# A change to a kernel

A Trainium2 kernel in Tile. Each change is traced through the code before it is run; then its result is given, and at the end why.

## The inputs

From the reference program:

~~~python
D_MODEL = 1024
BATCH = 1
SEQ = 512
DEPTH = 2
D_BRANCH = 512
M_HEADS = 4
M_HEAD_DIM = D_BRANCH // M_HEADS
M_CHUNK = 64
M_CONV = 4
R_BLOCKS = 8
R_BLOCK_DIM = D_BRANCH // R_BLOCKS
R_CONV = 4
R_C = 8.0
A_HEADS = 8
A_HEAD_DIM = D_BRANCH // A_HEADS
IDX_HEADS = 8
IDX_DIM = 64
TOPK_MAX = 256
Q_BLOCK = 128
ROPE_THETA = 10000.0
D_FF = 3 * D_MODEL
FFN_CONV = 3
EPS = 1e-6
IN_SPLITS = (
    2 * D_BRANCH,
    D_BRANCH,
    D_BRANCH,
    M_HEADS,
    M_HEADS,
    D_BRANCH,
    D_BRANCH,
    D_BRANCH,
    D_BRANCH,
    D_BRANCH,
    IDX_HEADS * IDX_DIM,
    IDX_DIM,
    IDX_HEADS,
    3 * D_MODEL,
)
N_IN = sum(IN_SPLITS)
CHUNK = 64
D_RWKV = D_MODEL // 2
HEAD_SIZE = 64
N_HEADS = D_RWKV // HEAD_SIZE
D_DECAY_LORA = max(32, int(round(1.8 * D_MODEL ** 0.5 / 32)) * 32)
D_AAA_LORA = max(32, int(round(1.8 * D_MODEL ** 0.5 / 32)) * 32)
D_MV_LORA = max(32, int(round(0.7 * D_MODEL ** 0.5 / 32)) * 32)
D_POOL = D_MODEL // 2
N_MOD = 6 * D_MODEL
def setup_inputs(seed=0):
    out = dict(first_inputs(seed))
    for name, value in second_inputs(seed + 1).items():
        if name != "x":
            out[name + "_2"] = value
    return out
def setup_inputs(seed=0):
    import zlib
    import numpy as np
    out = dict(_drawn_inputs(seed))
    spreads = {}
    factors = {'mlstm_conv_b': 5.5,
     'mlstm_i_bias': 64.0,
     'mlstm_norm': 5.305,
     'rglru_b_a': 44.713,
     'rglru_b_x': 23.775,
     'ffn_conv_b': 3.239,
     'norm_final': 2.729,
     'v_down_2': 2.987,
     'mu_v_2': 7.021,
     'w_up_2': 8.0,
     'a0_2': 8.0,
     'v0_2': 64.0,
     'v_up_2': 2.956,
     'k_k_2': 15.22,
     'k_a_2': 4.192,
     'lnx_g_2': 10.987,
     'lnx_b_2': 60.595,
     'pool_scale_2': 9.388,
     'norm_ffn': 4.118,
     'norm2_g_2': 3.491}
    for name, (base, spread) in spreads.items():
        noise = np.random.default_rng([zlib.crc32(name.encode()), seed]).standard_normal(out[name].shape)
        drawn = base * np.exp(spread * noise) if base else spread * noise
        out[name] = __import__('jax').numpy.asarray(drawn.astype(out[name].dtype))
    for name, factor in factors.items():
        out[name] = (out[name] * factor).astype(out[name].dtype)
    return out
~~~

## The kernel

This version passes the check below. Parts that the changes do not touch are left out, as marked.

~~~python
from contextlib import ExitStack, contextmanager
import ml_dtypes
import numpy as np
import concourse.bass as bass
import concourse.tile as tile
from concourse import mybir
from concourse._compat import with_exitstack
F32 = mybir.dt.float32
BF16 = mybir.dt.bfloat16
F32R = mybir.dt.float32r
I32 = mybir.dt.int32
ACTF = mybir.ActivationFunctionType
ALU = mybir.AluOpType
S = 512
DM = 1024
KD = 8
DEPTH = 2
MB = 4
NH_M = 4
DFF1 = 3072
DFF2 = 2816
UNIT = 1024
EPS_N = 1e-6
EPS_GN = 64e-5
NEG = -1e30
TOPK = 128
RWC = 64
PW = (2, 4, 8, 16)
EXP_HALF = 0.6065306597126334
# ... lines 30 to 35 left out
def _fm(key, kt, mts):
    gm = UNIT // (kt * 128)
    return [(key, g, kt, min(gm, mts - g * gm) * 128) for g in range((mts + gm - 1) // gm)]
def weight_units():
    u = []
    for l in range(DEPTH):
# ... lines 42 to 48 left out
        for c in range(6):
            u += _fm(("fg%d" % c, l), 8, 4) + _fm(("fu%d" % c, l), 8, 4) + _fm(("fd%d" % c, l), 4, 8)
    for l in range(DEPTH):
        u += _fm(("2s", l), 8, 3) + _fm(("2k", l), 8, 4) + _fm(("2r", l), 8, 4) + _fm(("2v", l), 8, 4)
# ... lines 53 to 56 left out
        for c in range(6):
            n = 4 if c < 5 else 2
            u += _fm(("2fg%d" % c, l), 8, n) + _fm(("2fu%d" % c, l), 8, n) + _fm(("2fd%d" % c, l), n, 8)
    return u
UNITS = weight_units()
UIDX = {(k, g): i for i, (k, g, _, _) in enumerate(UNITS)}
VEC = {}
def _vec_plan():
    n = 0
    def add(key, w):
        nonlocal n
        VEC[key] = (n, n + w)
        n += w
# ... lines 70 to 80 left out
NVEC = _vec_plan()
SMALL = {}
def _small_plan():
    n = 0
    for l in range(DEPTH):
        for k, w in (("wa", 512), ("wx", 512), ("wa2", 512), ("g0", 512), ("gv", 512), ("pw", 512)):
            SMALL[(k, l)] = (n, n + w)
            n += w
    return n
NSMALL = _small_plan()
CST = {}
def _cst_plan(block, items):
    o = 0
    for n, w in items:
        CST[n] = (block, o, o + w)
        o += w
    return o
# ... lines 98 to 103 left out
    def put(n, a):
        b, lo, hi = CST[n]
        cs[b][:, lo:hi] = a
# ... lines 107 to 129 left out
def pack(inp):
    inp = {k: np.asarray(v) for k, v in inp.items()}
    W = {}
    def fm(key, w):
        k, n = w.shape
        kt = k // 128
        if n % 128:
            w = np.concatenate([w, np.zeros((k, 128 - n % 128), w.dtype)], 1)
            n = w.shape[1]
        gm = UNIT // (kt * 128) * 128
        w = w.reshape(kt, 128, n).transpose(1, 0, 2)
        for g in range((n + gm - 1) // gm):
            W[key, g] = w[:, :, g * gm:(g + 1) * gm].reshape(128, -1)
    vec = np.zeros((128, NVEC), np.float32)
    def pv(key, a):
        lo, hi = VEC[key]
        vec[:, lo:hi] = np.ascontiguousarray(a).reshape(hi - lo, 128).T
    small = np.zeros((128, NSMALL), np.float32)
    def psm(key, a, r0=0):
        lo, hi = SMALL[key]
        small[r0:r0 + a.shape[0], lo:lo + a.shape[1]] = a
    for l in range(DEPTH):
        w = inp["w_in"][l]
        def c1(n):
            return w[:, OFF1[n][0]:OFF1[n][1]]
# ... lines 155 to 169 left out
        for c in range(6):
            s = slice(c * 512, (c + 1) * 512)
            fm(("fg%d" % c, l), inp["ffn_up"][l][:, :DFF1][:, s])
            fm(("fu%d" % c, l), inp["ffn_up"][l][:, DFF1:][:, s])
            fm(("fd%d" % c, l), inp["ffn_down"][l][s])
        pv(("nmix", l), inp["norm_mix"][l])
        pv(("cw", l), inp["mlstm_conv_w"][l])
# ... lines 177 to 210 left out
        fm(("2g0", l), w[:, 2336:3360])
        fm(("2g1", l), w[:, 3360:4384])
        fm(("2pr0", l), inp["proj_a_2"][l])
        fm(("2pr1", l), inp["proj_b_2"][l])
        fm(("2out", l), inp["w_out_2"][l])
        for c in range(6):
            s = slice(c * 512, min((c + 1) * 512, DFF2))
            fm(("2fg%d" % c, l), inp["w_gu_2"][l][:, :DFF2][:, s])
            fm(("2fu%d" % c, l), inp["w_gu_2"][l][:, DFF2:][:, s])
            fm(("2fd%d" % c, l), inp["w_down_2"][l][s])
        pv(("adab", l), inp["ada_b_2"][l])
        pv(("n1", l), inp["norm1_g_2"][l])
# ... lines 223 to 262 left out
def kernel_body(ctx: ExitStack, tc: tile.TileContext, aps: dict, out: bass.AP, taps=None, stop=None,
                           start=None):
    nc = tc.nc
    V, A, G, T = nc.vector, nc.scalar, nc.gpsimd, nc.tensor
    taps = taps or {}
    cp = ctx.enter_context(tc.tile_pool(name="cp", bufs=1))
    wp = ctx.enter_context(tc.tile_pool(name="wp", bufs=2))
    sp = ctx.enter_context(tc.tile_pool(name="sp", bufs=4))
    cur = {n: (ctx.enter_context(tc.tile_pool(name="u" + n, bufs=b)), "u") for n, b in (("h", 16), ("v", 4))}
    dp = ctx.enter_context(tc.tile_pool(name="dp", bufs=1, space=bass.MemoryType.DRAM))
    @contextmanager
    def phase(sb, ps):
        with ExitStack() as e:
            new = {k: (e.enter_context(tc.tile_pool(name="u" + k, bufs=n)), "u") for k, n in sb.items()}
            new.update({k: (e.enter_context(tc.tile_pool(name="p" + k, bufs=n, space=bass.MemoryType.PSUM)), "p")
                        for k, n in ps.items()})
            old = dict(cur)
            cur.update(new)
            yield
            cur.clear()
            cur.update(old)
    def first_of(*tags):
        return next(t for t in tags if t in cur)
    def U(name, tag, shape=(128, 512), dt=F32):
        return cur[tag][0].tile(list(shape), dt, name=name, tag="u" + tag)
    def SM(name, n, bufs=4):
        return sp.tile([128, n], F32, name=name, tag=name, bufs=bufs)
    def MX(name, tag="lin"):
        return cur[tag][0].tile([128, 512], F32, name=name, tag="p" + tag)
    def tap(name, tiles):
        if name in taps:
            o = taps[name]
            for i, t in enumerate(tiles):
                nc.scalar.dma_start(o[i], t.bitcast(F32) if t.dtype == F32R else t)
    def endstage(name):
        if stop == name:
            raise Stop()
    cst = {}
    def load_consts(b):
        if b == 0:
            cst[0] = cp.tile([128, NC0], F32, name="cst0")
            A.dma_start(cst[0], aps["c0"])
            return
        t = cp.tile([128, NC2 + NC3 // 2], F32, name=f"cst{b}", tag="cblk")
        n = NC1 if b == 1 else NC2 + NC3 // 2
        A.dma_start(t[:, :n], aps[f"c{b}"])
        cst[b] = t
        if b == 2:
            cst[3] = t[:, NC2:].bitcast(BF16)
    load_consts(0)
    vec = cp.tile([128, NVEC], F32, name="vec")
    A.dma_start(vec, aps["vec"])
    x = [cp.tile([128, S], F32, name=f"x{k}") for k in range(KD)]
    sums2 = cp.tile([128, 2 * S], F32, name="sums")
# ... lines 317 to 320 left out
    def C(n, lo=0, hi=None):
        k, a, b = CST[n]
        return cst[k][:, a + lo:(b if hi is None else a + hi)]
    def VC(k, l=0):
        a, b = VEC[k, l]
        return vec[:, a:b]
    ident = C("ident")
    def split(src, nm, tag, scale=1.0, ltag=None):
        H = U(nm + "H", tag, dt=F32R)
        L = U(nm + "L", ltag or tag, dt=F32R)
        if isinstance(scale, float) and scale == 1.0:
            A.copy(H, src)
            V.tensor_sub(L, src, H.bitcast(F32))
        else:
            A.activation(H, src, ACTF.Copy if isinstance(scale, float) else ACTF.Identity, bias=0.0, scale=scale)
            V.scalar_tensor_tensor(L, src, scale, H.bitcast(F32), op0=ALU.mult, op1=ALU.subtract)
        return H, L
    def wunit(key, g, tag=None, sub=None):
# ... lines 339 to 342 left out
        raw = wp.tile([128, UNIT], F32, name="raw", tag="raw", bufs=3)
        if tag:
            hl = [[U("w" + p, tag, dt=F32R) for _ in range(2)] for p in "hl"]
        else:
            hl = [[wp.tile([128, UNIT // 2], F32R, name="w" + p, tag="w" + p, bufs=5) for _ in range(2)] for p in "hl"]
# ... lines 348 to 350 left out
        with tc.high_priority(offset=300):
# ... lines 352 to 356 left out
        def part(k, c):
            o = slice(k % kc * n + c.start, k % kc * n + c.stop)
            return [t[:, o] for t in cut[k // kc]]
        return part
    HALVES = (slice(0, S // 2), slice(S // 2, S))
    ALL = slice(0, S)
    later = []
    def run_later(n=None):
        if n and later:
            later[0][0] -= n
        while later and (n is None or later[0][0] <= 0):
            later.pop(0)[1]()
    soon = []
    def run_soon():
        while soon:
            soon.pop(0)()
    def lin_fm(*a, **k):
        for _ in lin_steps(*a, **k):
            pass
    def lin_steps(key, mts, hs, evac, first=0, last=0, tag="lin", fine=0):
        kt = len(hs)
        gm = UNIT // (kt * 128)
        units = {}
        spare = first_of("fm", "f", "e")
        def fetch(m, tag):
            if m // gm not in units:
                units[m // gm] = wunit(key, m // gm, tag, G.tensor_tensor if fine else None)
        def part(m, ps, sl, k):
            wh, wl = units[m // gm](k, slice((m % gm) * 128, (m % gm) * 128 + 128))
            for i, (w_, h_) in enumerate(((wh, hs[k][0]), (wh, hs[k][1]), (wl, hs[k][0]))):
                T.matmul(ps[:, sl], w_, h_[:, sl], start=(k == 0 and i == 0), stop=(k == kt - 1 and i == 2))
            run_later(2 if sl is ALL else 1)
        if first:
            ps = [MX("lnt", t) for t in {"at": ("at", "at", "lin", "lin"), "T2": ("T2",) * 3,
                                         "x": ("x", "x", "x", "lin")}[first_of("at", "T2", "x")][:first]]
            for m in range(first):
                fetch(m, spare if m > 1 else None)
            for sl in HALVES:
                for m0 in range(0, first, 2):
                    for k in range(kt):
                        for m in range(m0, min(m0 + 2, first)):
                            part(m, ps[m], sl, k)
                run_later()
            for m in range(first):
                evac(m, ps[m])
                yield True
        for m in range(first, mts - last):
            units = {g: u for g, u in units.items() if g >= m // gm}
            fetch(m, None)
            ps = MX("lnt", tag)
            for k in range(kt):
                part(m, ps, ALL, k)
                if k == 3:
                    run_soon()
                if fine and k % fine == fine - 1 and k < kt - 1:
                    yield False
            evac(m, ps)
            yield True
        for m in range(mts - last, mts):
            fetch(m, spare)
        for sl in HALVES if last else ():
            for m in range(mts - last, mts):
                ps = MX("lnt", tag)
                for k in range(kt):
                    part(m, ps, sl, k)
                evac(m, ps, sl)
                yield True
    def lin_tm(*a, **k):
        for _ in tm_steps(*a, **k):
            pass
    def tm_steps(key, hs, evac, first=0, fine=0):
        pts = []
        def ev(m, ps):
            t = U("vT", "v")
            A.copy(t, ps)
            pts.append(t)
        yield from lin_steps(key, 4, hs, ev, first=first, fine=fine)
        for t in range(4):
            pt = MX("vt")
# ... lines 436 to 439 left out
    def rsqrt(v, n, nm):
        y = SM(nm + "y", n)
        t = SM(nm + "t", n)
        V.tensor_scalar(y.bitcast(I32), v.bitcast(I32), -0.5, float(0x5F3759DF), op0=ALU.mult, op1=ALU.add)
        for _ in range(3):
            V.tensor_mul(t, y, y)
            V.scalar_tensor_tensor(t, t, -0.5, v, op0=ALU.mult, op1=ALU.mult)
            V.scalar_tensor_tensor(y, t, 1.5, y, op0=ALU.add, op1=ALU.mult)
        return y
    def square(k, sl=ALL, g=None):
        for acc, sc in ((sums[0], 1.0),) + (((sums[1], g[:, k:k + 1]),) if g is not None else ()):
            if k == 0:
                A.activation(acc[:, sl], x[k][:, sl], ACTF.Square, scale=sc)
                continue
            sq = U("sq", "v")
            A.activation(sq[:, sl], x[k][:, sl], ACTF.Square, scale=sc)
            if k < 4 or sl is HALVES[1]:
                G.tensor_tensor(acc[:, sl], acc[:, sl], sq[:, sl], op=ALU.add)
            else:
                V.tensor_add(acc[:, sl], acc[:, sl], sq[:, sl])
    def bcast(r, dst, sl):
        dg = U("dg", "v", (128, 256))
        for t in range(2):
            V.tensor_scalar(dg[:, t * 128:(t + 1) * 128], ident, r[:, t:t + 1], None, op0=ALU.mult)
        R = MX("R", first_of("pb", "ch", "nm"))
        T.matmul(R[:, sl], C("ones"), dg, start=True, stop=True)
        A.copy(dst[:, sl], R[:, sl])
    def rms_finish(sl, twice=False):
        ms = MX("ms", first_of("pb", "ch", "nm"))
        for t in range(4 if twice else 2):
            o = sl.start + t % 2 * 128
            T.matmul(ms[:, t:t + 1], sums[t // 2][:, o:o + 128], C("ones", 0, 1), start=True, stop=True)
        n = 4 if twice else 2
        v = SM("rmsv", 4, 2)[:, :n]
        V.tensor_scalar(v[:, 0:2], ms[:, 0:2], 1.0 / DM, EPS_N, op0=ALU.mult, op1=ALU.add)
        if twice:
            V.tensor_scalar(v[:, 2:4], v[:, 0:2], EPS_N, None, op0=ALU.mult)
            V.scalar_tensor_tensor(v[:, 2:4], ms[:, 2:4], 1.0 / DM, v[:, 2:4], op0=ALU.mult, op1=ALU.add)
        r = rsqrt(v, n, "rms")
        yield
        if twice:
            bcast(r[:, 2:4], sums[0], sl)
            bcast(r[:, 0:2], sums[1], sl)
        else:
            bcast(r, sums[0], sl)
        yield
    def normed(g, shift=None):
        hs = [(U("hH", "h", dt=F32R), U("hL", "h", dt=F32R)) for _ in range(KD)]
        def half(sl):
            for k in range(KD):
                h = U("hn", "v", (128, 256))
                V.scalar_tensor_tensor(h, x[k][:, sl], g[:, k:k + 1], sums[0][:, sl], op0=ALU.mult, op1=ALU.mult)
                H, L = hs[k][0][:, sl], hs[k][1][:, sl]
                if shift is None:
                    A.copy(H, h)
                    if k in (1, 3, 5):
                        G.tensor_tensor(L, h, H.bitcast(F32), op=ALU.subtract)
                    else:
                        V.tensor_sub(L, h, H.bitcast(F32))
                else:
                    A.activation(H, h, ACTF.Identity, bias=shift[:, k:k + 1], scale=1.0)
                    V.scalar_tensor_tensor(L, h, shift[:, k:k + 1], H.bitcast(F32), op0=ALU.add, op1=ALU.subtract)
        ready.append(hs)
        return half
    ready = []
    D1, D2, D3, D4 = 5, 11, 14, 10
    def norm_halves(name, l):
        fused = (name, l) == ("mix2", 0)
        st = [rms_finish(sl, fused) for sl in HALVES]
        half = []
        def spread():
            next(st[0])
            half.append(final_norm(VC("fin")) if name == "final" else normed(*gain_shift(name, l)))
            half[0](HALVES[0])
        def spread2():
            next(st[1])
            half[0](HALVES[1])
        def one():
            later.extend([[D1, lambda: next(st[0])], [D2, spread]])
        def other():
            run_later()
            later.extend([[D3, lambda: next(st[1])], [D4, spread2]])
        return one, other
    def gain_shift(name, l):
        if name == "mix1":
            return VC("nmix", l),
        if name == "ffn1":
            return VC("nffn", l),
        if name == "ffn2":
            return gains[l][:, 8:16], mods[l][:, 24:32]
        if l:
            return gains[l][:, 0:8], mods[l][:, 0:8]
        gn = SM("gn", 8, 1)
        V.tensor_mul(gn, gains[l][:, 0:8], VC("nfin"))
        return gn, mods[l][:, 0:8]
    def taps_conv(ps, taps_w, bias, nt, tag="v"):
        y = U("cv", tag)
        A.activation(y, ps, ACTF.Identity, bias=bias, scale=taps_w[nt - 1])
        for d in range(1, nt):
            V.scalar_tensor_tensor(y[:, d:], ps[:, :S - d], taps_w[nt - 1 - d], y[:, d:], op0=ALU.mult, op1=ALU.add)
        return y
    def both(*gens):
        gens = [iter(g_) for g_ in gens]
        while gens:
            for g_ in list(gens):
                if next(g_, gens) is gens:
                    gens.remove(g_)
            yield
    def together(*gens):
        for _ in both(*gens):
            pass
    def lent(gen, n):
        for _ in range(n):
            if next(gen, gen) is gen:
                return
            yield
    def merge(*a):
        for _ in merge_steps(*a):
            pass
    def merge_steps(key_g, key_b, l, hs, ys, merged, tag, ytag, fine=0):
        yhl = [split(y, "y", ytag, sc) for y, sc in ys]
        gt = []
        def evg(m, ps):
            t = U("gt", tag)
            A.activation(t, ps, ACTF.Tanh, scale=0.5)
            gt.append(t)
        def evb(m, ps):
            if merged[m] is None:
                t = U("mg", tag)
                V.scalar_tensor_tensor(t, gt[m], 1.0, ps, op0=ALU.add, op1=ALU.mult)
                merged[m] = t
            else:
                t = U("mt", tag)
                V.scalar_tensor_tensor(t, gt[m], 1.0, ps, op0=ALU.add, op1=ALU.mult)
                G.tensor_tensor(merged[m], merged[m], t, op=ALU.add)
        sg, sb = lin_steps((key_g, l), 8, hs, evg, fine=fine), lin_steps((key_b, l), 8, yhl, evb, fine=fine)
        for _ in range(8):
            for st in sg, sb:
                while not next(st):
                    yield
                yield
    CS = {}
    def rope_tables():
        C2, S2 = U("C2", "rope"), U("S2", "rope")
        CS["c"], CS["s"] = C2, S2
        pi32 = U("pi32", "v", dt=I32)
        A.dma_start(pi32, bass.AP(tensor=aps["pos"].tensor, offset=aps["pos"].offset, ap=[[0, 128], [1, S]]))
        ang = U("ang", "v")
        V.tensor_copy(ang, pi32)
        V.tensor_scalar(ang, ang, C("inv"), None, op0=ALU.mult)
        two_pi = 2 * np.pi
        parts, rest = [], two_pi
        for nb in (5, 13, 21):
            p = np.floor(rest * 2.0 ** nb) / 2.0 ** nb
            parts.append(float(p))
            rest -= p
        parts.append(float(np.float32(rest)))
        MAGIC = 12582912.0
        for dst, ph in ((S2, 0.0), (C2, 0.25)):
            k = U("kk", "v")
            V.tensor_scalar(k, ang, float(np.float32(1 / two_pi)), ph, op0=ALU.mult, op1=ALU.add)
            V.tensor_scalar(k, k, MAGIC, None, op0=ALU.add)
            V.tensor_scalar(k, k, MAGIC, None, op0=ALU.subtract)
            r = U("rr", "v")
            V.scalar_tensor_tensor(r, k, -parts[0], ang, op0=ALU.mult, op1=ALU.add)
            for p in parts[1:]:
                V.scalar_tensor_tensor(r, k, -p, r, op0=ALU.mult, op1=ALU.add)
            if ph:
                V.tensor_scalar(r, r, float(np.pi / 2), None, op0=ALU.add)
            V.tensor_scalar(r, r, 3.14159, -3.14159, op0=ALU.min, op1=ALU.max)
            A.activation(dst, r, ACTF.Sin)
        V.tensor_scalar(S2, S2, C("sgn"), None, op0=ALU.mult)
    def rope(q, n, o, ps=None):
        sw = U("sw", "t")
        for i in range(0, n, 32):
            A.dma_start(sw[i:i + 32], q[i ^ 32:(i ^ 32) + 32])
        V.tensor_mul(o[:n], q[:n] if ps is None else ps, CS["c"][:n])
        G.tensor_tensor(sw[:n], sw[:n], CS["s"][:n], op=ALU.mult)
        G.tensor_tensor(o[:n], o[:n], sw[:n], op=ALU.add)
    def rope_ev(lst, nm, tag):
        def ev(m, ps):
            q = U("rq", "t")
            A.copy(q, ps)
            lst.append(U(nm, tag))
            rope(q, 128, lst[m], ps)
        return ev
    def dsa_mask(j, qi, kid, wcol, masks):
        wd = 128 * (j + 1)
        acc = U("sc", "sc")
        for h in range(8):
            e, p = h % 2, h // 2
            ps = MX("is", "pb")
            T.matmul(ps[:, :wd], qi[p][64 * e:64 * e + 64, j * 128:j * 128 + 128], kid[64 * e:64 * e + 64, :wd],
                     start=True, stop=True)
            rl = U("rl", "rl")
            A.activation(rl[:, :wd], ps[:, :wd], ACTF.Relu, scale=64 ** -0.5 * 8 ** -0.5)
            w_ = wcol[:, j, 4 + h:5 + h]
            if h == 0:
                V.tensor_scalar(acc[:, :wd], rl[:, :wd], w_, None, op0=ALU.mult)
            else:
                V.scalar_tensor_tensor(acc[:, :wd], rl[:, :wd], w_, acc[:, :wd], op0=ALU.mult, op1=ALU.add)
            yield
        V.tensor_add(acc[:, wd - 128:wd], acc[:, wd - 128:wd], C("dmask"))
        for r in range(TOPK // 8):
            m8 = SM("m8", 8)
            V.max(m8, acc[:, :wd])
            V.match_replace(acc[:, :wd], m8, acc[:, :wd], -3e38)
            yield
        V.tensor_scalar(acc[:, :wd], acc[:, :wd], -2e38, NEG, op0=ALU.is_gt, op1=ALU.mult)
        masks[j] = acc[:, :wd]
    def dsa_attend(j, q, k, v, mk, yc):
        wd = 128 * (j + 1)
        pv = MX("pv", "pv")
        lgs, pts = {}, {}
        def softmax(h):
            p, r = h // 2, slice(64 * (h % 2), 64 * (h % 2) + 64)
            ps = MX("at", "at")
            T.matmul(ps[:, :wd], q[p][r, j * 128:j * 128 + 128], k[p][r, :wd], start=True, stop=True)
            lg = lgs[h] = U("lg", "t")
            mrow = SM("mrow", 1, 8)
            V.tensor_tensor_reduce(out=lg[:, :wd], in0=ps[:, :wd], in1=mk, scale=64 ** -0.5, scalar=-3e38,
                                   op0=ALU.add, op1=ALU.max, accum_out=mrow)
            nm = SM("nmrow", 1, 8)
            V.tensor_scalar(nm, mrow, -1.0, None, op0=ALU.mult)
            sm = SM("srow", 1, 8)
            A.activation(lg[:, :wd], lg[:, :wd], ACTF.Exp, bias=nm, accum_out=sm)
            rs = SM("rrow", 1, 8)
            V.reciprocal(rs, sm)
            A.activation(lg[:, :wd], lg[:, :wd], ACTF.Copy, scale=rs)
        def transposed(h):
            tp = MX("tp", "at")
            for i in range(j + 1):
                T.transpose(tp[:, i * 128:i * 128 + 128], lgs[h][:, i * 128:i * 128 + 128], ident)
            pts[h] = U("pt", "t")
            A.copy(pts[h][:, :wd], tp[:, :wd])
        def values(h):
            p, r = h // 2, slice(64 * (h % 2), 64 * (h % 2) + 64)
            for i in range(j + 1):
                T.matmul(pv[r, p * 128:p * 128 + 128], v[i][:, h * 64:h * 64 + 64], pts[h][:, i * 128:i * 128 + 128],
                         start=(i == 0), stop=(i == j))
# ... lines 680 to 691 left out
    def dsa(q, k, v, qi, kid, wcol, yc):
        masks = {0: C("dmask")}
        for j in range(4):
            yield from both(dsa_attend(j, q, k, v, masks[j], yc), dsa_mask(j + 1, qi, kid, wcol, masks) if j < 3 else ())
    def mlstm(smt, l, q, k, v, mo, ya):
# ... lines 697 to 724 left out
        for h in range(4):
# ... lines 726 to 732 left out
            P = []
            for i in range(4):
                D = U("D", "t")
# ... lines 736 to 740 left out
                V.scalar_tensor_tensor(D[:, i * 128:], sp_[:, i * 128:], 0.25 * 128 ** -0.5, D[:, i * 128:],
                                       op0=ALU.mult, op1=ALU.mult)
                P.append(D)
                yield
            num = U("num", "t", (128, 4, 129))
# ... lines 746 to 772 left out
            V.scalar_tensor_tensor(mo[h], mo[h], 1.0, yt, op0=ALU.add, op1=ALU.mult)
            ya.append(mo[h])
            yield
    def rglru(l, xc, gl):
        for t in gl:
            A.activation(t, t, ACTF.Gelu_apprx_tanh)
        tmp = U("spl", "t")
        spl, t0, hb = tmp[:, 0:4], tmp[:, 4:8], tmp[:, 8:16]
        lam = VC("lam", l)
        A.activation(t0, lam, ACTF.Abs)
        A.activation(t0, t0, ACTF.Exp, scale=-1.0)
        A.activation(t0, t0, ACTF.Ln, bias=1.0)
        V.tensor_scalar(spl, lam, -1.0, 0.0, op0=ALU.mult, op1=ALU.max)
        V.tensor_add(spl, spl, t0)
        V.tensor_scalar(spl, spl, 2.0, None, op0=ALU.mult)
        V.tensor_scalar(hb[:, 0:4], VC("rba", l), 0.5, None, op0=ALU.mult)
        V.tensor_scalar(hb[:, 4:8], VC("rbx", l), 0.5, None, op0=ALU.mult)
        wax = {}
        for nm in ("wa", "wx"):
            wax[nm] = U("sw" + nm, "t")
            lo = SMALL[nm, l][0]
            nc.sync.dma_start(wax[nm], aps["small"][:, lo:lo + 512])
        ns = tmp[:, 16:20]
        V.tensor_scalar(ns, spl, -2.0, None, op0=ALU.mult)
        tr, dec = [], []
        for i in range(4):
            tr.append(U("tr", "t"))
            ti = U("ti", "t")
            for nm, t, c in (("wa", tr[i], i), ("wx", ti, 4 + i)):
                ps = MX("rps")
                T.matmul(ps, wax[nm][:, i * 128:i * 128 + 128], xc[i], start=True, stop=True)
                A.activation(t, ps, ACTF.Tanh, bias=hb[:, c:c + 1], scale=0.5)
            dec.append(U("dec", "fm"))
            A.activation(dec[i], tr[i], ACTF.Exp, bias=ns[:, i:i + 1], scale=ns[:, i:i + 1])
            A.activation(tr[i], tr[i], ACTF.Tanh, bias=spl[:, i:i + 1], scale=spl[:, i:i + 1])
            V.scalar_tensor_tensor(xc[i], ti, 1.0, xc[i], op0=ALU.add, op1=ALU.mult)
            yield
        for i in range(4):
            A.activation(tr[i], tr[i], ACTF.Sqrt, scale=0.25)
            V.tensor_mul(xc[i], xc[i], tr[i])
            V.scalar_tensor_tensor(xc[i], dec[i], 1.0, xc[i], op0=ALU.add, op1=ALU.mult)
            V.tensor_tensor_scan(tr[i], dec[i], xc[i], 0.0, op0=ALU.mult, op1=ALU.add)
            V.tensor_mul(gl[i], tr[i], gl[i])
            yield
    def ffn(l, hs, chunks, names, glu, upd, nxt):
        gs = [{} for _ in chunks]
        order = sorted(range(len(chunks)), key=lambda c: (c > 0) * chunks[c])
        def gates(c):
            def ev(m, ps):
                gs[c][m] = glu(c, m, ps)
            lin_fm((names[0] % c, l), chunks[c], hs, ev, first=4 if c == order[0] else 0)
        gates(order[0])
        for j, c in enumerate(order):
            hid = []
            def ev_u(m, ps):
                h, sc = gs[c][m](ps)
                hid.append(split(h, "f", "c", sc))
            lin_fm((names[1] % c, l), chunks[c], hs, ev_u, tag="x")
            if c != order[-1]:
                gates(order[j + 1])
            if c == order[-1]:
                lin_fm((names[2] % c, l), 8, hid, finishing(8, upd, *nxt), last=8)
            else:
                lin_fm((names[2] % c, l), 8, hid, upd)
            for _ in range((3, 3, 2, 2, 2, 0)[j]):
                if ada_todo:
                    ada_step()
    def add1(m, ps, sl=ALL):
        V.tensor_add(x[m][:, sl], x[m][:, sl], ps[:, sl])
    def finishing(mts, upd, name, l):
        one, other = norm_halves(name, l)
        def f(m, ps, sl=ALL):
            upd(m, ps, sl)
            square(m, sl, VC("nfin") if (name, l) == ("mix2", 0) else None)
            if m == mts - 1:
                (one if sl is HALVES[0] else other)()
        return f
    def mix1(l):
        hs = ready.pop()
        tap(f"h{l}", [h for h, _ in hs])
        v = []
        def ev_v(t, ps):
            vt = U("v", "fd")
            A.copy(vt, ps)
            v.append(vt)
        lin_tm(("av", l), hs, ev_v, first=4)
        if l == 0:
            rope_tables()
        smt = U("smt", "fd")
        lin_fm(("sm", l), 1, hs, lambda m, ps: A.copy(smt, ps))
        tp = MX("wt")
        for t in range(4):
            T.transpose(tp[:, t * 128:t * 128 + 128], smt[:, t * 128:t * 128 + 128], ident)
        wcol = SM("wcol", 48, 1).rearrange("p (t c) -> p t c", t=4)
        A.copy(wcol, tp.rearrange("p (t c) -> p t c", t=4)[:, :, 64:76])
        kid = U("kid", "fd")
        rope(smt, 64, kid)
        A.dma_start(kid[64:128], kid[0:64])
        qi, q, k = [], [], []
        lin_fm(("qi", l), 4, hs, rope_ev(qi, "qi", "fd"))
        lin_fm(("aq", l), 4, hs, rope_ev(q, "q", "fd"))
        lin_fm(("ak", l), 4, hs, rope_ev(k, "k", "fd"))
        yc = [U("yc", "fd") for _ in range(4)]
        cw, cb = VC("cw", l), VC("cb", l)
        qk, mv, mo = [], [], []
        def ev_qk(m, ps):
            y = taps_conv(ps, [cw[:, t * 8 + m:t * 8 + m + 1] for t in range(4)], cb[:, m:m + 1], 4)
            s = U("qk", "fm")
            A.activation(s, y, ACTF.Tanh, scale=0.5)
            V.scalar_tensor_tensor(s, s, 1.0, y, op0=ALU.add, op1=ALU.mult)
            qk.append(s)
        def ev_mv(t, ps):
            vt = U("mv", "fm", (128, 4, 129))
            A.copy(vt[:, :, :128], ps.rearrange("p (h d) -> p h d", h=4))
            G.memset(vt[:, :, 128:129], 1.0)
            mv.append(vt)
        def ev_mo(m, ps):
            t = U("mo", "fm")
            A.activation(t, ps, ACTF.Tanh, scale=0.5)
            mo.append(t)
        def beside():
            yield from lin_steps(("qk", l), 8, hs, ev_qk, fine=1)
            yield from tm_steps(("mv", l), hs, ev_mv, fine=1)
            yield from lin_steps(("mo", l), 4, hs, ev_mo, fine=1)
        together(dsa(q, k, v, qi, kid, wcol, yc), beside())
        del q, k, v, qi, kid
        tap(f"yc{l}", yc)
        rcw, rcb = VC("rcw", l), VC("rcb", l)
        ya, xc, gl = [], [], []
        def ev_rx(m, ps):
            xc.append(taps_conv(ps, [rcw[:, t * 4 + m:t * 4 + m + 1] for t in range(4)], rcb[:, m:m + 1], 4, "fd"))
        def ev_rg(m, ps):
            gl.append(U("rg", "fd"))
            A.copy(gl[m], ps)
        def beside():
            yield from lin_steps(("rx", l), 4, hs, ev_rx, fine=2)
            yield from lin_steps(("rg", l), 4, hs, ev_rg, fine=2)
        together(mlstm(smt, l, qk[:4], qk[4:], mv, mo, ya), beside())
        tap(f"ya{l}", ya)
        endstage(f"mix{l}")
        merged = [None] * 8
        mnh = SM("mnh", 4, 1)
        V.tensor_scalar(mnh, VC("mn", l), 0.5, None, op0=ALU.mult)
        together(rglru(l, xc, gl), merge_steps("g2", "br2", l, hs, [(y, 1.0) for y in yc], merged, "fd", "fd", 2))
        tap(f"yb{l}", gl)
        merge("g0", "br0", l, hs, [(y, mnh[:, i:i + 1]) for i, y in enumerate(ya)], merged, "fd", "fd")
        merge("g1", "br1", l, hs, [(y, 1.0) for y in gl], merged, "fd", "fm")
        mhl = [split(t, "m", "fd", 0.5) for t in merged]
        lin_fm(("out", l), 8, mhl, finishing(8, add1, "ffn1", l), last=4)
        tap(f"xm{l}", x)
        endstage(f"xm{l}")
    def ffn1(l):
        hs = ready.pop()
        fcw, fcb = VC("fcw", l), VC("fcb", l)
        def glu(c, m, ps):
            j = 4 * c + m
            y = taps_conv(ps, [fcw[:, t * 24 + j:t * 24 + j + 1] for t in range(3)], fcb[:, j:j + 1], 3, "y")
            A.activation(y, y, ACTF.Gelu_apprx_tanh)
            def fin(ps_u):
                V.tensor_mul(y, y, ps_u)
                return y, 1.0
            return fin
        ffn(l, hs, [4] * 6, ("fg%d", "fu%d", "fd%d"), glu, add1, ("mix1", l + 1) if l < DEPTH - 1 else ("mix2", 0))
        tap(f"xf{l}", x)
        endstage(f"xf{l}")
    def final_norm(g):
        def half(sl):
            for k in range(KD):
                V.scalar_tensor_tensor(x[k][:, sl], x[k][:, sl], g[:, k:k + 1], sums[0][:, sl], op0=ALU.mult,
                                       op1=ALU.mult)
                nc.sync.dma_start(out[k * 128:(k + 1) * 128, sl], x[k][:, sl])
        return half
    mods = [cp.tile([128, 48], F32, name=f"mod{l}") for l in range(DEPTH)]
    gains = [cp.tile([128, 16], F32, name=f"gain{l}") for l in range(DEPTH)]
    csilu = cp.tile([128, 8], F32, name="csilu")
    ada_todo = [(l, g) for l in range(DEPTH) for g in range(12)]
    def ada_step():
        l, g = ada_todo.pop(0)
        if (l, g) == (0, 0):
            ct = U("ctanh", "ada")[:, 0:8]
            A.activation(ct, VC("c"), ACTF.Tanh, scale=0.5)
            V.scalar_tensor_tensor(csilu, ct, 1.0, VC("c"), op0=ALU.add, op1=ALU.mult)
            V.tensor_scalar(csilu, csilu, 0.5, None, op0=ALU.mult)
        acc = U("adacc", "ada")
        for k in range(8):
            w = U("adaw", "ada")
            nc.sync.dma_start(w, aps["ada"][l, k, :, g * 512:(g + 1) * 512])
            if k == 0:
                V.tensor_scalar(acc, w, csilu[:, 0:1], None, op0=ALU.mult)
            else:
                V.scalar_tensor_tensor(acc, w, csilu[:, k:k + 1], acc, op0=ALU.mult, op1=ALU.add)
        pm = MX("pm")
        for n in range(4):
            T.transpose(pm[:, n * 128:n * 128 + 128], acc[:, n * 128:n * 128 + 128], ident)
        m = mods[l][:, g * 4:g * 4 + 4]
        V.reduce_sum(m, pm.rearrange("p (n k) -> p n k", n=4), axis=mybir.AxisListType.X)
        V.tensor_add(m, m, VC("adab", l)[:, g * 4:g * 4 + 4])
        if g == 11:
            for i, n in enumerate(("n1", "n2")):
                sc = mods[l][:, (8, 32)[i]:(16, 40)[i]]
                V.scalar_tensor_tensor(gains[l][:, 8 * i:8 * i + 8], sc, 1.0, VC(n, l), op0=ALU.add, op1=ALU.mult)
    def small(nm, l, tag):
        t = U("sm_" + nm, tag)
        lo = SMALL[nm, l][0]
        nc.sync.dma_start(t, aps["small"][:, lo:lo + 512])
        return t
    vfd = dp.tile([4, 128, 512], F32, name="vfd")
    def upd(md, o):
        def f(m, ps, sl=ALL):
            V.scalar_tensor_tensor(x[m][:, sl], ps[:, sl], md[:, o + m:o + m + 1], x[m][:, sl], op0=ALU.mult, op1=ALU.add)
        return f
    xd = dp.tile([8, 128, 512], F32, name="xd")
    def mix2(l):
        md = mods[l]
        hs = ready.pop()
        fused = l == 0
        vf, y = x[:4], x[4:]
        mu = VC("mu", l)
        om = SM("om", 15, 1)
        V.tensor_scalar(om, mu, -1.0, 1.0, op0=ALU.mult, op1=ALU.add)
        def shift(y_, ps, c):
            A.activation(y_, ps, ACTF.Identity, bias=0.0, scale=om[:, c:c + 1])
            V.scalar_tensor_tensor(y_[:, 1:], ps[:, :S - 1], mu[:, c:c + 1], y_[:, 1:], op0=ALU.mult, op1=ALU.add)
        def shift_ev(lst, c0, nm, tag):
            def ev(m, ps):
                lst.append(U(nm, tag))
                shift(lst[m], ps, c0 + m)
            return ev
        ss, rr, kf = [], [], []
        lin_fm(("2s", l), 3, hs, shift_ev(ss, 12, "ss", "f"), first=3)
        A.activation(ss[0][0:64], ss[0][0:64], ACTF.Tanh)
        for i in (1, 2):
            n = 128 if i == 1 else 32
            A.activation(ss[i][:n], ss[i][:n], ACTF.Tanh, scale=0.5)
            V.tensor_scalar(ss[i][:n], ss[i][:n], 0.5, 0.5, op0=ALU.mult, op1=ALU.add)
        hb = SM("h2b", 12, 1)
        for i, n in enumerate(("w0", "a0", "v0")):
            V.tensor_scalar(hb[:, 4 * i:4 * i + 4], VC(n, l), 0.5, None, op0=ALU.mult)
        wsm = {}
        rows = {"wup": ("wa2", 0, 64), "aup": ("wa2", 64, 128), "gup0": ("g0", 0, 128), "gup1": ("gv", 0, 32),
                "vup": ("gv", 32, 64)}
        def lora(nm, src, i, ps=None, start=True, stop=True, tag="T2"):
            ps = ps or MX("lo", tag)
            n, lo, hi = rows[nm]
            T.matmul(ps, wsm[n][lo:hi, i * 128:i * 128 + 128], src[lo:hi], start=start, stop=stop)
            return ps
        for k in range(KD):
            if fused:
                V.scalar_tensor_tensor(x[k], x[k], VC("nfin")[:, k:k + 1], sums[1], op0=ALU.mult, op1=ALU.mult)
            nc.sync.dma_start(xd[k], x[k])
        rw = Rwkv(l, ss, rr, kf, vf, y, lora, hb)
        def preps(p):
            while len(kf) <= p:
                yield
            yield from rw.prep(p)
            while len(rr) <= p:
                yield
            rw.prep_r(p)
        def kr():
            wsm.update({n: small(n, l, "f") for n in ("wa2", "gv")})
            yield from lin_steps(("2k", l), 4, hs, shift_ev(kf, 4, "kf", "f"), fine=2)
            yield from lin_steps(("2r", l), 4, hs, shift_ev(rr, 0, "rr", "f"), fine=2)
        together(kr(), *[preps(p) for p in range(4)])
        def ev_vf(m, ps):
            shift(vf[m], ps, 8 + m)
            rw.bonus(m)
        pwt = small("pw", l, "f")
        yb = []
        def ev_p(g, ps):
            win = PW[g]
            z = U("z", "v")
            A.copy(z, ps)
            cs = U("cs", "v")
            V.tensor_tensor_scan(cs, C("ones")[:, 0:1].to_broadcast([128, S]), z, 0.0, op0=ALU.mult, op1=ALU.add)
            d = U("d", "v")
            V.tensor_mul(d[:, :win], cs[:, :win], C("invc", g * 16, g * 16 + win))
            V.tensor_sub(d[:, win:], cs[:, win:], cs[:, :S - win])
            V.tensor_sub(d[:, :win], d[:, :win], z[:, :win])
            V.scalar_tensor_tensor(d[:, win:], d[:, win:], 1.0 / win, z[:, win:], op0=ALU.mult, op1=ALU.subtract)
            def project():
                p2 = MX("p2")
                T.matmul(p2, pwt[:, g * 128:g * 128 + 128], d, start=True, stop=True)
                t = U("yb2", "f")
                A.copy(t, p2)
                yb.append(t)
            soon.append(project)
        merged = [None] * 8
        psc = VC("ps", l)
        gt1 = []
        def ev_g1(m, ps):
            gt1.append(U("gt1", "bk"))
            A.activation(gt1[m], ps, ACTF.Tanh, scale=0.5)
        def ev_b1(m, ps):
            merged[m] = U("mg", "f")
            V.scalar_tensor_tensor(merged[m], gt1[m], 1.0, ps, op0=ALU.add, op1=ALU.mult)
        def beside():
            yield from lin_steps(("2p", l), 4, hs, ev_p, fine=2)
            tap(f"2yb{l}", yb)
            yield from lin_steps(("2g1", l), 8, hs, ev_g1, fine=2)
        together(rw.invert(), lin_steps(("2v", l), 4, hs, ev_vf, fine=2))
        rw.begin()
        NQ = S // (2 * RWC)
        fill = beside()
        together(rw.ready(0), lent(fill, 3))
        for Q in range(NQ - 1):
            together(rw.chain(Q), rw.ready(Q + 1), lent(fill, 15))
        for _ in fill:
            pass
        run_soon()
        yb = [split(t, "y", "f", psc[:, i:i + 1]) for i, t in enumerate(yb)]
        together(rw.chain(NQ - 1), lin_steps(("2pr1", l), 8, yb, ev_b1, fine=2))
        gt0 = []
        def ev_g0(m, ps):
            gt0.append(U("gt0", "f"))
            A.activation(gt0[m], ps, ACTF.Tanh, scale=0.5)
        wsm["g0"] = small("g0", l, "f")
        def gate():
            for p in range(4):
                yield
                gp = lora("gup0", ss[1], p, stop=False, tag="ch")
                lora("gup1", ss[2], p, ps=gp, start=False)
                V.tensor_mul(y[p], y[p], gp)
        together(lin_steps(("2g0", l), 8, hs, ev_g0, fine=4), gate())
        tap(f"2ya{l}", y)
        yhl = [split(t, "y", "f") for t in y]
        endstage(f"2mix{l}")
        for k in range(KD):
            nc.sync.dma_start(x[k], xd[k])
        def ev_b0(m, ps):
            t = U("mt", "f")
            V.scalar_tensor_tensor(t, gt0[m], 1.0, ps, op0=ALU.add, op1=ALU.mult)
            G.tensor_tensor(merged[m], merged[m], t, op=ALU.add)
        lin_fm(("2pr0", l), 8, yhl, ev_b0, tag="T2")
        mhl = [split(t, "m", "bk", 0.5, "ar") for t in merged]
        lin_fm(("2out", l), 8, mhl, finishing(8, upd(md, 16), "ffn2", l), last=4)
        tap(f"2xm{l}", x)
        endstage(f"2xm{l}")
    def ffn2(l):
        md = mods[l]
        hs = ready.pop()
        def glu(c, m, ps):
            y = U("sg", "y")
            A.activation(y, ps, ACTF.Silu)
            def fin(ps_u):
                V.tensor_mul(y, y, ps_u)
                return y, 1.0
            return fin
        ffn(l, hs, [4] * 5 + [2], ("2fg%d", "2fu%d", "2fd%d"), glu, upd(md, 40), ("mix2", l + 1) if l < DEPTH - 1 else ("final", 0))
        tap(f"2xf{l}", x)
    def c4(t):
        return t.rearrange("p (c t) -> p c t", c=4)
    def msk(n, hi=128):
        return C(n)[:hi].unsqueeze(1).to_broadcast([hi, 4, CST[n][2] - CST[n][1]])
    class Rwkv:
        NC = S // RWC
        def __init__(self, l, ss, rr, kf, vf, y, lora, hb):
            self.l, self.ss, self.rr, self.kf, self.vf, self.y, self.lora, self.hb = l, ss, rr, kf, vf, y, lora, hb
            self.AR, self.BK, self.W, self.k2 = [], [], [], []
            self.ka = SM("ka", 8, 2)
            V.tensor_scalar(self.ka[:, 0:4], VC("ka", l), 0.5, None, op0=ALU.mult)
            V.tensor_scalar(self.ka[:, 4:8], VC("ka", l), -0.5, 1.0, op0=ALU.mult, op1=ALU.add)
            self.wc = SM("wc", self.NC * 4, 2).rearrange("p (c q) -> p c q", c=self.NC)
            self.AH, self.BKT = {}, {}
            self.st = None
        def prep(self, p):
            l, ss, kf, lora, hb, NC = self.l, self.ss, self.kf, self.lora, self.hb, self.NC
            ps = lora("wup", ss[0], p)
            lw = U("lw", "f")
            A.activation(lw, ps, ACTF.Tanh, bias=hb[:, p:p + 1], scale=0.5)
            G.tensor_scalar(lw, lw, -0.5 * EXP_HALF, -0.5 * EXP_HALF, op0=ALU.mult, op1=ALU.add)
            Lc = U("Lc", "f")
            V.tensor_tensor_scan(Lc, C("cs"), lw, 0.0, op0=ALU.mult, op1=ALU.add)
            yield
            ps = lora("aup", ss[0], p)
            a = U("a", "f")
            A.activation(a, ps, ACTF.Tanh, bias=hb[:, 4 + p:5 + p], scale=0.5)
            kcol = VC("kk", l)[:, p:p + 1]
            sq = U("ksq", "f")
            A.activation(sq, kf[p], ACTF.Square, scale=kcol)
            yield
            n2 = MX("n2", "ch")
            for t in range(4):
                T.matmul(n2[:, 2 * t:2 * t + 2], sq[:, t * 128:t * 128 + 128], C("hsel"), start=True, stop=True)
            nv = SM("knv", 8)
            V.tensor_scalar(nv, n2[:, 0:8], 1e-24, None, op0=ALU.max)
            rn = rsqrt(nv, 8, "kn")
            yield
            yield
            rb = U("rnb", "f", (128, 8, 64))
            A.copy(rb, rn.unsqueeze(2).to_broadcast([128, 8, 64]))
            yield
            Rn = MX("Rn", "ch")
            for t in range(4):
                T.transpose(Rn[:, t * 128:t * 128 + 128], rb[:, 2 * t:2 * t + 2].rearrange("p h d -> p (h d)"), ident)
            kk = U("kkn", "f")
            V.scalar_tensor_tensor(kk, kf[p], kcol, Rn, op0=ALU.mult, op1=ALU.mult)
            k2 = U("k2", "f")
            A.activation(k2, a, ACTF.Identity, bias=self.ka[:, 4 + p:5 + p], scale=self.ka[:, p:p + 1])
            G.tensor_tensor(k2, k2, kf[p], op=ALU.mult)
            yield
            W = U("W", "f")
            A.activation(W, Lc, ACTF.Exp)
            Wi = U("Wi", "f")
            A.activation(Wi, Lc, ACTF.Exp, scale=-1.0)
            G.tensor_tensor(Lc, Lc, lw, op=ALU.subtract)
            A.activation(Lc, Lc, ACTF.Exp)
            V.scalar_tensor_tensor(a, a, 1.0, kk, op0=ALU.add, op1=ALU.mult)
            G.tensor_copy(self.wc[:, :, p], W.rearrange("p (c t) -> p c t", c=NC)[:, :, RWC - 1])
            yield
            for q in range(2):
                hs_ = slice(q * 256, q * 256 + 256)
                bk = U("bk", "bk", (128, 4, 2, 64))
                V.scalar_tensor_tensor(bk[:, :, 0], c4(a[:, hs_]), 0.5, c4(Wi[:, hs_]), op0=ALU.mult, op1=ALU.mult)
                V.tensor_mul(bk[:, :, 1], c4(k2[:, hs_]), c4(Wi[:, hs_]))
                ar = U("ar", "ar", (128, 4, 2, 64))
                V.tensor_mul(ar[:, :, 0], c4(Lc[:, hs_]), c4(kk[:, hs_]))
                self.BK.append(bk)
                self.AR.append(ar)
            self.W.append(W)
            self.k2.append(k2)
        def prep_r(self, p):
            rr = self.rr[p]
            for q in range(2):
                hs_ = slice(q * 256, q * 256 + 256)
                V.tensor_mul(self.AR[2 * p + q][:, :, 1], c4(self.W[p][:, hs_]), c4(rr[:, hs_]))
            V.scalar_tensor_tensor(rr, rr, VC("rk", self.l)[:, p:p + 1], self.k2[p], op0=ALU.mult, op1=ALU.mult)
        def bonus(self, p):
            l, vf = self.l, self.vf
            bp = MX("bp", "ch")
# ... lines 1202 to 1215 left out
        def begin(self):
            self.sbd = [t.rearrange("p (q h v) -> p q h v", q=4, h=2) for t in sums]
            self.swd = U("swd", "f", (128, 4, 64))
            for t in self.sbd:
                G.memset(t.rearrange("p q h v -> p (q h v)"), 0.0)
        def invert(self):
            AR, BK, NC = self.AR, self.BK, self.NC
# ... lines 1223 to 1251 left out
        def ready(self, Q):
            BK, wc = self.BK, self.wc
            tn = U("tn", "f", (128, 16, 32))
            X = U("X", "f", (128, 16, 32))
# ... lines 1256 to 1293 left out
        def chain(self, Q):
            AR, AH, BKT, wc, vf, y = self.AR, self.AH, self.BKT, self.wc, self.vf, self.y
            sbd, swd, NC = self.sbd, self.swd, self.NC
            for e in range(2):
# ... lines 1298 to 1311 left out
                R = MX("R", "ch")
# ... lines 1313 to 1387 left out
    try:
        ps_f = dict(lin=4, nm=1, x=3)
        load_consts(1)
        with phase(dict(rope=2), {}):
            for l in range(DEPTH):
                with phase(dict(fd=20, sc=3, rl=2, t=8, fm=16), dict(lin=3, pv=1, pb=2, at=2)):
                    if l == 0:
                        halves = norm_halves("mix1", 0)
# ... lines 1396 to 1406 left out
        for l in range(DEPTH):
            with phase(dict(bk=8, ar=8, room=1, f=33), dict(lin=2, ch=3, T2=3)):
                mix2(l)
            with phase(dict(c=20, y=8, e=16), ps_f):
# ... lines 1411 to 1415 left out
def kernel(**inputs):
# ... lines 1417 to 1421 left out
    for name, a in pack(inputs).items():
        arrays[f"in_{name}_dram"] = a
        aps[name] = nc.dram_tensor(f"in_{name}_dram", a.shape, mybir.dt.from_np(a.dtype), kind="ExternalInput").ap()
    out = nc.dram_tensor("out_0_dram", (DM, S), F32, kind="ExternalOutput").ap()
# ... lines 1426 to 1430 left out
~~~

## The check

Each version is built for the chip and then run in the instruction-level simulator with its race detector on. The run must end, and the outputs must be finite and agree with the reference within bounds. A version can fail by a data race, a semaphore race, a deadlock, NaN or inf, wrong values, a read of memory that it has not written, or a refusal by the build. The simulator fills memory that was never written with NaN and refuses most reads of bytes that still belong to an earlier tile. Tile gives a tile its slot at its first write; tiles of one tag take their slots in the order in which the code first writes them, while other ready work may be reordered; a deadlock over slots is found when the kernel is built. The race detector takes semaphore waits and drains, with what follows from them, as order. Queue order serves between TensorE's matmuls and transposes, except in the row-tile case below; on another engine it does not order a compute instruction's write after an earlier compute instruction's read, whatever the distance. It also counts as data races, when nothing orders them, two engines on one PSUM bank and 32-partition quadrant, reads included; two matmuls from different row tiles of one tiling mode into one bank and quadrant; and two Pool instructions in which different Q7 cores both read or both write the same 16 partitions, the cores being counted from each operand's start partition. A wait on an engine's compute instruction covers its earlier compute instructions. Most reads of SBUF or PSUM bytes last written under another tensor's name are refused, padding included.

## Change 1, to the kernel above

~~~diff
--- before.py
+++ after.py
@@ -556,7 +556,7 @@
     def merge(*a):
         for _ in merge_steps(*a):
             pass
-    def merge_steps(key_g, key_b, l, hs, ys, merged, tag, ytag, fine=0):
+    def merge_steps(key_g, key_b, l, hs, ys, merged, tag, ytag, fine=0, done=None):
         yhl = [split(y, "y", ytag, sc) for y, sc in ys]
         gt = []
         def evg(m, ps):
@@ -572,6 +572,8 @@
                 t = U("mt", tag)
                 V.scalar_tensor_tensor(t, gt[m], 1.0, ps, op0=ALU.add, op1=ALU.mult)
                 G.tensor_tensor(merged[m], merged[m], t, op=ALU.add)
+            if done and m:
+                done(m - 1)
         sg, sb = lin_steps((key_g, l), 8, hs, evg, fine=fine), lin_steps((key_b, l), 8, yhl, evb, fine=fine)
         for _ in range(8):
             for st in sg, sb:
@@ -916,8 +918,11 @@
         together(rglru(l, xc, gl), merge_steps("g2", "br2", l, hs, [(y, 1.0) for y in yc], merged, "fd", "fd", 2))
         tap(f"yb{l}", gl)
         merge("g0", "br0", l, hs, [(y, mnh[:, i:i + 1]) for i, y in enumerate(ya)], merged, "fd", "fd")
-        merge("g1", "br1", l, hs, [(y, 1.0) for y in gl], merged, "fd", "fm")
-        mhl = [split(t, "m", "fd", 0.5) for t in merged]
+        mhl = []
+        def halve(m):
+            mhl.append(split(merged[m], "m", "fm", 0.5))
+        merge("g1", "br1", l, hs, [(y, 1.0) for y in gl], merged, "fd", "fd", 0, halve)
+        halve(7)
         lin_fm(("out", l), 8, mhl, finishing(8, add1, "ffn1", l), last=4)
         tap(f"xm{l}", x)
         endstage(f"xm{l}")
@@ -1102,8 +1107,13 @@
             t = U("mt", "f")
             V.scalar_tensor_tensor(t, gt0[m], 1.0, ps, op0=ALU.add, op1=ALU.mult)
             G.tensor_tensor(merged[m], merged[m], t, op=ALU.add)
+            if m:
+                halve(m - 1)
+        mhl = []
+        def halve(m):
+            mhl.append(split(merged[m], "m", "bk", 0.5, "ar"))
         lin_fm(("2pr0", l), 8, yhl, ev_b0, tag="T2")
-        mhl = [split(t, "m", "bk", 0.5, "ar") for t in merged]
+        halve(7)
         lin_fm(("2out", l), 8, mhl, finishing(8, upd(md, 16), "ffn2", l), last=4)
         tap(f"2xm{l}", x)
         endstage(f"2xm{l}")
~~~

### Trace

1. Hunks in diff order.
 - `merge_steps` gains `done=None`.
 - `evb` calls `done(m - 1)` when `m > 0`.
 - In `mix1`, `halve(m)` splits `merged[m]` into tag `fm` (before: `fd`). The `g1`/`br1` merge takes `ytag` `fd` (before: `fm`), and `halve(7)` follows it.
 - In `mix2`, `ev_b0` calls `halve(m - 1)`, and `mhl` and `halve` are defined before the `2pr0` call. The tags `bk` and `ar` are unchanged.
 - No semaphore or shape is touched. The pools concerned are `fd=20`, `fm=16`, `bk=8`, `ar=8`.

2. Names and indices. In `mix1`, `evb` at m=1 calls `halve(0)`, at m=4 `halve(3)`, at m=7 `halve(6)`, and then `halve(7)` runs outside. That gives eight pairs in the order 0..7. `merged[m-1]` received its last add (`G.tensor_tensor(merged[m], ...)`) one step earlier under the same name. `done` is None for `g2` and `g0`. In `mix2`, `halve` is bound before `lin_fm(("2pr0", l), ...)` first calls `ev_b0`. Scale 0.5 is a float other than 1.0, so the `ACTF.Copy` branch is used as before. Values would be the same.

3. Operands. `split` writes an F32R SBUF tile on ScalarE and one on VectorE from SBUF sources. No PSUM operand enters on Pool, and both VectorE SBUF inputs start at partition 0. Legal on every count.

4. `mix2` slots. `mhl` H goes to `bk` (8) and L to `ar` (8). Before the change these came after all of `2pr0`; now they start at m=1. The `gt1` tiles in `bk` were last read in `ev_b1`, during `2pr1`, which precedes `2g0` and `2pr0`. The `BK`/`AR` tiles belong to the Rwkv chain, which ends there too (part of its body is left out). Eight H in 8 slots and eight L in 8 slots fit. The weights of `2out` with `last=4` take `first_of("fm","f","e")` = `f`, which is unaffected. This part closes.

5. `fd` during the `g2` merge. Live at the start: `yc` 4, `xc` 4, `gl` 4 = 12. The splits of `yc` add 8 while `yc` drains, leaving 16. `rglru` finishes with `xc`, which leaves `gl` 4 + `yhl` 8 = 12. At m=7: 12 + `mg0..6` = 19, and `gt7` makes 20. `mg7` reads the PSUM of the last `br2` matmuls, so `yhl` can be released before that write. It fits, and it ends with `gl` 4 + `mg` 8 = 12.

6. `fd` during the `g0` merge. `yhl = [split(y, "y", ytag, sc) ...]` with `ytag="fd"` takes 8 more: 12 + 8 = 20, all slots. The next `fd` first write is `t = U("gt", tag)` in `evg(0)`, number 21. How did the earlier code get past this? Its `g1` splits of `gl` wrote tag `fm`. They need only `gl`, already final after `rglru`, and `fm` slots. `fm` held `qk` 8, `mv` 4, `mo` 4 and `dec` 4, all finished or finishing by then. Those splits do not queue behind `gt0` of `fd`, so as ready work they can be moved ahead; they are the last readers of `gl`, and 4 `fd` slots come free. 16 + `gt` + `mt` then fits in 20. The count agrees with the passing constant.

7. The same place after the change. The `g1` splits of `gl` now write `U("yH", "fd")` and `U("yL", "fd")`. First writes within one tag keep code order, so they stand behind `gt0` of `g0`. Which other tile of the 20 could be released for `gt0`?
 - `gl` 4: the last readers are exactly those splits, behind `gt0`.
 - `mg` 8: each still takes the `g0` add, then the `g1` add, then `halve`. All follow `gt0`.
 - `yhl` 8: read by the `br0` matmuls of m=0..7. Could these all run early? They write `MX("lnt", "lin")` with `lin=3`. In order, the PSUM tiles are g0 m=0, br0 m=0, g0 m=1, then br0 m=1 needs a fourth. The first waits for `evg(0)`, which needs `gt0`'s slot; the second waits for `evb(0)`, which reads `gt[0]`; the third waits for `gt1`. No bank is released, so m=7 is never reached.
 - `smt`, `yc`, `xc` are already out of the count.
 So `gt0` waits for a slot that only work behind `gt0` can free. The cycle holds for any choice of ready work.

8. `fm` in the `out` projection. `mhl` now holds 8 H + 8 L = 16 tiles in `fm`, which has 16 slots. `lin_fm(("out", l), 8, mhl, ..., last=4)` runs `for m in range(mts - last, mts): fetch(m, spare)` with `spare = first_of("fm", ...)` = `fm`. Here kt=8 and gm = 1024 // 1024 = 1, so m=4..7 are four units, each with `U("w" + p, tag, dt=F32R) for _ in range(2)` for h and l: 4 tiles, 16 in all. Do any `mhl` tiles leave first? `part` reads `hs[k][0]` and `hs[k][1]` for all k in the matmuls of m=4..7 as well, which themselves need those weight tiles. The weights of m=4 need slots held by operands of the m=4 matmuls. This is a second cycle, independent of the first. Part of `wunit` is left out, but the allocation line and its tag are printed.

9. Remaining hazards. The earlier splits read `merged[m-1]` after a Pool add, a dependency that Tile tracks, so no race arises. PSUM tags and their use are unchanged, and no semaphore is written by hand. SBUF totals stay the same, since no pool grew.

10. Weighing. Numerics, operands and names close. The `fd` pool runs out at `gt0` of the layer 0 `g0` merge (21 tiles for 20 slots, with the release of `gl` now behind it). The `fm` pool runs out later, at the `out` weights (16 held, up to 16 more wanted). Both are certain on every schedule, and the first is met first. The forecast is a slot deadlock found while the kernel is built.

Verdict before the run: it deadlocks (chance of passing: 4 in 100).

### Result

The version deadlocked.

~~~text
DeadlockException: Deadlock detected!
Tile cst2_18206 (needed by I-18207, InstDMACopy from kernel.py::308) is waiting for a slot of tag 'cblk' of pool 'cp' (bufs=1); all of that tag's slots are held by cst1_108.
Tile om_25082 (needed by I-25083, InstTensorScalarPtr from kernel.py::997) is waiting for a slot of tag 'om' (without tag= or offset=, a tile's tag is its name) of pool 'sp' (bufs=1); all of that tag's slots are held by om_18229.
Tile h2b_25330 (needed by I-25331, InstTensorScalarPtr from kernel.py::1015) is waiting for a slot of tag 'h2b' (without tag= or offset=, a tile's tag is its name) of pool 'sp' (bufs=1); all of that tag's slots are held by h2b_18487.
Tile adacc_6954 (needed by I-6957, InstTensorScalarPtr from kernel.py::966) is waiting for a slot of tag 'uada' of pool 'uada' (bufs=4); all of that tag's slots are held by adacc_6386, adacc_6418, adacc_6450, adaw_6955.
Tile gt_4131 (needed by I-4132, InstActivation from kernel.py::564) is waiting for a slot of tag 'ufd' of pool 'ufd' (bufs=20); all of that tag's slots are held by mg_3674, mg_3736, mg_3798, mg_3850, mg_3912, mg_3964, mg_4026, mg_4078, rg_3217, rg_3288, rg_3351, rg_3440, yH_4080, yH_4084, yH_4088, yH_4092, yL_4081, yL_4085, yL_4089, yL_4093.
Tile lnt_4196 (needed by I-4197, InstMatmult from kernel.py::387) is waiting for a slot of tag 'plin' of pool 'plin' (bufs=3); all of that tag's slots are held by lnt_4106, lnt_4143, lnt_4169.
Tile raw_4365 (needed by I-4370, InstDMACopy from kernel.py::350) is waiting for a slot of tag 'raw' (without tag= or offset=, a tile's tag is its name) of pool 'wp' (bufs=3); all of that tag's slots are held by raw_4249, raw_4275, raw_4328.
Tile wh_4251 (needed by I-4257, InstTensorCopy from kernel.py::354) is waiting for a slot of tag 'wh' (without tag= or offset=, a tile's tag is its name) of pool 'wp' (bufs=5); all of that tag's slots are held by wh_4134, wh_4135, wh_4213, wh_4214, wh_4250.
[cut]
~~~

## Trying a fix

Step 7 found it: `gt_4131` is `gt0`, and the 20 holders are 8 `mg`, 4 `rg` and 8 `yH`/`yL`. The `g1` merge needs `ytag` `fm` again. Step 8's `fm` cycle stays hidden behind it, so `halve` must split into `fd`.

~~~diff
--- before.py
+++ after.py
@@ -921,6 +921,6 @@
         mhl = []
         def halve(m):
-            mhl.append(split(merged[m], "m", "fm", 0.5))
-        merge("g1", "br1", l, hs, [(y, 1.0) for y in gl], merged, "fd", "fd", 0, halve)
+            mhl.append(split(merged[m], "m", "fd", 0.5))
+        merge("g1", "br1", l, hs, [(y, 1.0) for y in gl], merged, "fd", "fm", 0, halve)
         halve(7)
         lin_fm(("out", l), 8, mhl, finishing(8, add1, "ffn1", l), last=4)
~~~

The `gl` splits again write `fm`, so `gl` can leave before `gt0`, as in the passing version. The new load is the early pairs in `fd`: in `evb(7)`, 12 split tiles, 2 `mg`, `gt` and `mt` make 16, and `halve(6)` brings 18 of 20. The `out` weights find 16 `fm` slots with no `mhl` in them. The remaining risk is the early `bk`/`ar` splits in `mix2`, beside left-out lines; it looks small. Chance of passing: 90 in 100.

The patched version passed the check.

The run confirms that the patched version builds, runs and agrees with the reference in the check; it was not run on a chip. The patch cures the fault for the check. It gives up the change's two tag moves in `mix1` and keeps the early halving there and in `mix2`. The `halve` line was not tested alone. "`halve` must split into `fd`" is too strong: step 8 rules out `fm`, not other tags with room. "The `g1` merge needs `ytag` `fm` again" is too strong as well: what matters is that the splits of `gl` do not stand behind `gt0` in `fd`.

## Why change 1 failed

The deciding rule comes from the check: tiles of one tag get their slots in the order in which the code first writes them, while work of another tag may be moved ahead. In the kernel before the change, the `gl` splits wrote `fm`, so they could run before `gt` and free slots of `fd`. The change put them behind `gt` in the same tag.

On a chip. The build stops while the instructions are being ordered, so no program exists and nothing reaches a chip.

The trace in hindsight. The forecast was right. Steps 6 and 7 decided it. The message bears out step 7's count and holders, and the patched version's pass agrees with step 6's account of the `fm` splits. Step 8's second cycle was not run alone: the failing build stopped with the first cycle in it, and the patched version has neither, because its `gl` splits go to `fm` and its halved tiles go to `fd`. That step also rested on partly omitted `wunit`. Step 4 rested partly on left-out Rwkv lines; the patched version passes with the `mix2` changes in place, which settles that doubt for the check.

To carry over. When a split or copy moves to another pool tag, list which tiles its reads release, and check that its new place in that tag's first-write order is not behind a tile that needs those slots.
